# A change to a kernel

A Trainium2 kernel in Tile. Each change is traced through the code before it is run; then its result is given, and at the end why.

## The reference

~~~python
import jax, jax.numpy as jnp
from jax import lax
import numpy as np
D_MODEL = 1024
BATCH = 1
SEQ = 2048
DEPTH = 2
CHUNK = 64
MIX_WIDTH = D_MODEL
ATT_HEADS = 8
ATT_HEAD_DIM = 64
ATT_WIDTH = ATT_HEADS * ATT_HEAD_DIM
LEFT_CHUNKS = 8
BAND = (LEFT_CHUNKS + 1) * CHUNK
REL_CLIP = 256
RET_HEADS = 4
RET_HEAD_DIM = 128
RET_WIDTH = RET_HEADS * RET_HEAD_DIM
SPLIT_WIDTHS = (ATT_WIDTH, ATT_WIDTH, ATT_WIDTH, ATT_WIDTH,
                RET_WIDTH, RET_WIDTH, RET_WIDTH, RET_WIDTH)
IN_WIDTH = sum(SPLIT_WIDTHS)
EPS = 1e-6
ROPE_BASE = 10000.0
NEG_INF = -1e30
kernel_name = "hybrid_chunked_attn_retention"
def rms_norm(x, gain=None):
    xf = x.astype(jnp.float32)
    y = xf * lax.rsqrt(jnp.mean(xf * xf, axis=-1, keepdims=True) + EPS)
    if gain is not None:
        y = y * gain.astype(jnp.float32)
    return y.astype(x.dtype)
def rotary_tables(positions, dim):
    inv_freq = 1.0 / (ROPE_BASE ** jnp.linspace(0.0, 1.0, dim // 2, dtype=jnp.float32))
    ang = positions.astype(jnp.float32)[:, None] * inv_freq[None, :]
    return jnp.cos(ang), jnp.sin(ang)
def apply_rotary(t, cos, sin):
    t1, t2 = jnp.split(t, 2, axis=-1)
    c = cos[None, :, None, :]
    s = sin[None, :, None, :]
    return jnp.concatenate([t1 * c - t2 * s, t1 * s + t2 * c], axis=-1)
def chunked_rel_attention(q, k, v, rel_bias):
    b, s, h, dh = q.shape
    nc = s // CHUNK
    qc = q.astype(jnp.float32).reshape(b, nc, CHUNK, h, dh)
    pad = ((0, 0), (LEFT_CHUNKS * CHUNK, 0), (0, 0), (0, 0))
    kp = jnp.pad(k.astype(jnp.float32), pad).reshape(b, nc + LEFT_CHUNKS, CHUNK, h, dh)
    vp = jnp.pad(v.astype(jnp.float32), pad).reshape(b, nc + LEFT_CHUNKS, CHUNK, h, dh)
    kb = jnp.concatenate([kp[:, j:j + nc] for j in range(LEFT_CHUNKS + 1)], axis=2)
    vb = jnp.concatenate([vp[:, j:j + nc] for j in range(LEFT_CHUNKS + 1)], axis=2)
    scores = jnp.einsum("bnqhd,bnkhd->bnhqk", qc, kb) * (dh ** -0.5)
    q_off = jnp.arange(CHUNK)[:, None] + LEFT_CHUNKS * CHUNK
    k_off = jnp.arange(BAND)[None, :]
    dist = q_off - k_off
    bias = rel_bias.astype(jnp.float32)[:, jnp.clip(dist, -REL_CLIP, REL_CLIP) + REL_CLIP]
    key_pos = (jnp.arange(nc)[:, None] - LEFT_CHUNKS) * CHUNK + k_off
    valid = (key_pos >= 0)[None, :, None, None, :]
    scores = jnp.where(valid, scores + bias[None, None], NEG_INF)
    p = jax.nn.softmax(scores, axis=-1)
    out = jnp.einsum("bnhqk,bnkhd->bnqhd", p, vb)
    return out.reshape(b, s, h * dh)
def chunkwise_retention(q, k, v, cos, sin):
    b, s, h, dk = q.shape
    dv = v.shape[-1]
    nc = s // CHUNK
    q = apply_rotary(q.astype(jnp.float32), cos, sin)
    k = apply_rotary(k.astype(jnp.float32), cos, sin) * (dk ** -0.5)
    v = v.astype(jnp.float32)
    log_g = jnp.log1p(-jnp.exp2(-5.0 - jnp.arange(h, dtype=jnp.float32)))
    idx = jnp.arange(CHUNK, dtype=jnp.float32)
    intra_decay = jnp.exp(jnp.abs(idx[:, None] - idx[None, :])[None] * log_g[:, None, None])
    k_decay = jnp.exp((CHUNK - 1 - idx)[None, :] * log_g[:, None])
    q_decay = jnp.exp((idx + 1.0)[None, :] * log_g[:, None])
    chunk_decay = jnp.exp(CHUNK * log_g)
    qc = q.reshape(b, nc, CHUNK, h, dk)
    kc = k.reshape(b, nc, CHUNK, h, dk)
    vc = v.reshape(b, nc, CHUNK, h, dv)
    att = jnp.einsum("bnihd,bnjhd->bnhij", qc, kc) * intra_decay[None, None]
    o_intra = jnp.einsum("bnhij,bnjhe->bnihe", att, vc)
    kv = jnp.einsum("bnjhd,hj,bnjhe->bnhde", kc, k_decay, vc)
    def step(state, kv_n):
        return state * chunk_decay[None, :, None, None] + kv_n, state
    _, states = lax.scan(step, jnp.zeros((b, h, dk, dv), jnp.float32), jnp.moveaxis(kv, 1, 0))
    states = jnp.moveaxis(states, 0, 1)
    o_inter = jnp.einsum("bnihd,hi,bnhde->bnihe", qc, q_decay, states)
    o = rms_norm(o_intra + o_inter)
    return o.reshape(b, s, h * dv)
def hybrid_layer(x, norm_gain, w_in, w_out, rel_bias, cos, sin):
    b, s, _ = x.shape
    hn = rms_norm(x, norm_gain)
    proj = hn @ w_in.astype(hn.dtype)
    cuts = list(np.cumsum(SPLIT_WIDTHS)[:-1])
    aq, ak, av, ag, rq, rk, rv, rg = jnp.split(proj, cuts, axis=-1)
    ya = chunked_rel_attention(aq.reshape(b, s, ATT_HEADS, ATT_HEAD_DIM),
                               ak.reshape(b, s, ATT_HEADS, ATT_HEAD_DIM),
                               av.reshape(b, s, ATT_HEADS, ATT_HEAD_DIM), rel_bias)
    yr = chunkwise_retention(rq.reshape(b, s, RET_HEADS, RET_HEAD_DIM),
                             rk.reshape(b, s, RET_HEADS, RET_HEAD_DIM),
                             rv.reshape(b, s, RET_HEADS, RET_HEAD_DIM), cos, sin)
    y = jnp.concatenate([ya * jax.nn.silu(ag.astype(jnp.float32)),
                         yr * jax.nn.silu(rg.astype(jnp.float32))], axis=-1).astype(x.dtype)
    return x + y @ w_out.astype(x.dtype)
def setup_inputs(seed: int = 0) -> dict:
    key = jax.random.key(seed)
    kx, kg, ki, ko, kb, kf = jax.random.split(key, 6)
    x = jax.random.normal(kx, (BATCH, SEQ, D_MODEL), jnp.float32)
    positions = jnp.arange(SEQ, dtype=jnp.int32)
    norm_gain = 1.0 + 0.02 * jax.random.normal(kg, (DEPTH, D_MODEL), jnp.float32)
    w_in = jax.random.normal(ki, (DEPTH, D_MODEL, IN_WIDTH), jnp.float32) * D_MODEL ** -0.5
    w_out = jax.random.normal(ko, (DEPTH, MIX_WIDTH, D_MODEL), jnp.float32) * MIX_WIDTH ** -0.5
    rel_bias = 0.1 * jax.random.normal(kb, (DEPTH, ATT_HEADS, 2 * REL_CLIP + 1), jnp.float32)
    final_gain = 1.0 + 0.02 * jax.random.normal(kf, (D_MODEL,), jnp.float32)
    return {"x": x, "positions": positions, "norm_gain": norm_gain, "w_in": w_in,
            "w_out": w_out, "rel_bias": rel_bias, "final_gain": final_gain}
def reference(x, positions, norm_gain, w_in, w_out, rel_bias, final_gain):
    cos, sin = rotary_tables(positions, RET_HEAD_DIM)
    for layer in range(DEPTH):
        x = hybrid_layer(x, norm_gain[layer], w_in[layer], w_out[layer], rel_bias[layer], cos, sin)
    return rms_norm(x, final_gain)
_drawn_inputs = setup_inputs
def setup_inputs(seed=0):
    import zlib
    import numpy as np
    out = dict(_drawn_inputs(seed))
    spreads = {}
    factors = {'rel_bias': 8.0, 'final_gain': 2.703}
    for name, (base, spread) in spreads.items():
        noise = np.random.default_rng([zlib.crc32(name.encode()), seed]).standard_normal(out[name].shape)
        drawn = base * np.exp(spread * noise) if base else spread * noise
        out[name] = __import__('jax').numpy.asarray(drawn.astype(out[name].dtype))
    for name, factor in factors.items():
        out[name] = (out[name] * factor).astype(out[name].dtype)
    return out
~~~

## The kernel

This version passes the check below. Parts that the changes do not touch are left out, as marked.

~~~python
from contextlib import ExitStack
import concourse.bass as bass
import concourse.tile as tile
from concourse import mybir
from concourse.masks import make_identity
from concourse._compat import with_exitstack
F16 = mybir.dt.float16
BF16 = mybir.dt.bfloat16
F32 = mybir.dt.float32
I32 = mybir.dt.int32
AF = mybir.ActivationFunctionType
ALU = mybir.AluOpType
AX = mybir.AxisListType
PSUM = bass.MemoryType.PSUM
DRAM = bass.MemoryType.DRAM
P = 128
EPS = 1e-6
SQRT_HALF_PI = 1.5707963267948966
RELW = 767
NEG = -1e20
LN_PSC = 10 * 0.6931471805599453
@with_exitstack
def hybrid_trunk(ctx: ExitStack, tc: tile.TileContext, x, pos, gain, gcol, w_in, w_out, rel, fgain,
                 invf, dmask, dcol, out):
    nc = tc.nc
    SEQ, D = x.shape
    DEPTH = w_in.shape[0]
    KT = D // P
    NT = SEQ // P
    NS = SEQ // 512
    NSW = 4
    act, dve, pool, pe, sp = nc.scalar, nc.vector, nc.gpsimd, nc.tensor, nc.sync
    cp = ctx.enter_context(tc.tile_pool(name="cp", bufs=1))
    b1 = ctx.enter_context(tc.tile_pool(name="b1", bufs=1))
    b2 = ctx.enter_context(tc.tile_pool(name="b2", bufs=2))
    b3 = ctx.enter_context(tc.tile_pool(name="b3", bufs=3))
    hp = ctx.enter_context(tc.tile_pool(name="hp", bufs=NS))
    w4 = ctx.enter_context(tc.tile_pool(name="w4", bufs=5))
    gp = ctx.enter_context(tc.tile_pool(name="gp", bufs=5))
    dp = ctx.enter_context(tc.tile_pool(name="dp", bufs=1, space=DRAM))
    psD = ctx.enter_context(tc.tile_pool(name="psD", bufs=2, space=PSUM))
    psS = ctx.enter_context(tc.tile_pool(name="psS", bufs=1, space=PSUM))
    psR = ctx.enter_context(tc.tile_pool(name="psR", bufs=4, space=PSUM))
    warm = cp.tile([P, 1], F32, tag="warm", name="warm")
    pool.memset(warm, 0.0)
    act.activation(warm, warm, AF.Exp)
    ones = cp.tile([P, 1], BF16, tag="ones", name="ones")
    pool.memset(ones, 1.0)
    ident = cp.tile([P, P], F32, tag="ident", name="ident")
    make_identity(nc, ident)
    nident = cp.tile([P, P], BF16, tag="nident", name="nident")
    pool.tensor_scalar(nident, ident, -1.0, None, op0=ALU.mult)
    lnsc = cp.tile([P, 1], F32, tag="lnsc", name="lnsc")
    pool.memset(lnsc, LN_PSC)
    mhalf = cp.tile([P, 1], F32, tag="mhalf", name="mhalf")
    pool.memset(mhalf, -0.5)
    invf_sb = cp.tile([P, 1], F32, tag="invf", name="invf_sb")
    gsb = cp.tile([P, DEPTH * KT], F32, tag="gsb", name="gsb")
    msk = cp.tile([P, 4, P], F32, tag="msk", name="msk")
    dcs = cp.tile([P, 12], F32, tag="dcs", name="dcs")
    y_d = [dp.tile([P, D], F32, tag=f"y_d{t}", name=f"y_d{t}") for t in range(NT)]
    x_d = [dp.tile([P, D], F32, tag=f"x_d{t}", name=f"x_d{t}") for t in range(NT)]
    tab_d = [dp.tile([2, P, 512], F32, tag=f"tab{n}", name=f"tab{n}") for n in range(NS)]
    TWO_PI = 6.283185307179586
    P1 = TWO_PI * 4096.0
    PA, PB, PC, PD = 25600.0, 134.0, 1.921875, 84.0 / 16384.0
    PE_ = P1 - PA - PB - PC - PD
    QA = 6.28125
    QB = round((TWO_PI - QA) * 2.0 ** 21) / 2.0 ** 21
    QC = TWO_PI - QA - QB
    MAGIC = 12582912.0
    PI_CL = 3.14159250259399414
    def tables(ns, wks):
        for n, wk in zip(ns, wks):
            ang, k, r, k2 = (wk[:, i, :] for i in range(4))
            pi = k2.bitcast(I32)
            for hf in range(2):
                o = n * 512 + hf * 256
                sp.dma_start(pi[hf * 64:(hf + 1) * 64, :], pos[None, o:o + 256].to_broadcast([64, 256]))
            def mulsub(dst, kk, c):
                dve.scalar_tensor_tensor(out=dst, in0=kk, scalar=-c, in1=dst, op0=ALU.mult, op1=ALU.add)
            def rnd(dst, src, mul):
                dve.tensor_scalar(dst, src, mul, MAGIC, op0=ALU.mult, op1=ALU.add)
                dve.tensor_scalar(dst, dst, -MAGIC, None, op0=ALU.add)
            dve.tensor_copy(ang, pi)
            dve.tensor_scalar(ang, ang, invf_sb[:, 0:1], None, op0=ALU.mult)
            rnd(k, ang, 1.0 / P1)
            for c in (PA, PB, PC):
                mulsub(ang, k, c)
            yield
            dve.tensor_scalar(k2, k, -(PD + PE_), None, op0=ALU.mult)
            dve.tensor_tensor(k2, k2, ang, op=ALU.add)
            rnd(k2, k2, 1.0 / TWO_PI)
            mulsub(ang, k2, QA)
            mulsub(ang, k, PD)
            yield
            mulsub(ang, k2, QB)
            mulsub(ang, k, PE_)
            mulsub(ang, k2, QC)
            yield
            dve.tensor_scalar(ang, ang, PI_CL, -PI_CL, op0=ALU.min, op1=ALU.max)
            dve.tensor_scalar(k, ang, SQRT_HALF_PI, -TWO_PI, op0=ALU.is_gt, op1=ALU.mult)
            dve.tensor_tensor(k, k, ang, op=ALU.add)
            dve.tensor_scalar(k, k, SQRT_HALF_PI, PI_CL, op0=ALU.add, op1=ALU.min)
            yield
        for wk in wks:
            ang, k, r, k2 = (wk[:, i, :] for i in range(4))
            act.activation(r, ang, AF.Sin)
            act.activation(k2, k, AF.Sin)
            dve.tensor_scalar(ang, r, -1.0, None, op0=ALU.mult)
        yield
        for n, wk in zip(ns, wks):
            ang, k, r, k2 = (wk[:, i, :] for i in range(4))
            for hf in range(2):
                sl = slice(hf * 64, hf * 64 + 64)
                cs = slice(hf * 256, hf * 256 + 256)
                sp.dma_start(tab_d[n][0, 0:64, cs], k2[sl, :])
                sp.dma_start(tab_d[n][0, 64:128, cs], k2[sl, :])
                sp.dma_start(tab_d[n][1, 0:64, cs], ang[sl, :])
                sp.dma_start(tab_d[n][1, 64:128, cs], r[sl, :])
            yield
    class St:
        pass
    def pow2_scale(mx, lo, nm):
        e = b2.tile([P, 1], I32, tag="p2e", name=f"e{nm}")
        s = b2.tile([P, 1], I32, tag="p2s", name=f"s{nm}", bufs=8)
        i = b2.tile([P, 1], I32, tag="p2i", name=f"i{nm}", bufs=24)
        dve.tensor_scalar(mx, mx, lo, None, op0=ALU.max)
        dve.tensor_scalar(e, mx.bitcast(I32), 0x7F800000, None, op0=ALU.bitwise_and)
        dve.tensor_scalar(i, e, float(14 << 23), None, op0=ALU.subtract)
        dve.tensor_scalar(s, e, -1.0, float(268 << 23), op0=ALU.mult, op1=ALU.add)
        return s.bitcast(F32), i.bitcast(F32)
    def norm_scale(sq, nm, ig=None, k=14):
        e = b2.tile([P, 1], I32, tag="p2e", name=f"e{nm}")
        s = b2.tile([P, 1], I32, tag="p2s", name=f"s{nm}", bufs=8)
        i = b2.tile([P, 1], I32, tag="p2i", name=f"i{nm}", bufs=24)
        dve.tensor_scalar(e, sq.bitcast(I32), 24, 23, op0=ALU.logical_shift_right, op1=ALU.logical_shift_left)
        dve.tensor_scalar(s, e, -1.0, float((190 + k) << 23), op0=ALU.mult, op1=ALU.add)
        dve.tensor_scalar(i, e, float((64 - k) << 23), None, op0=ALU.add)
        if ig is not None:
            dve.tensor_tensor(i.bitcast(F32), i.bitcast(F32), ig, op=ALU.mult)
        return s.bitcast(F32), i.bitcast(F32)
    gains = {}
    def gain_load(l):
        g = gains[l]
        g.b = cp.tile([P, D], F32, tag="gb", name=f"gb{l}")
        sp.dma_start(g.b, gain[l:l + 1, :].to_broadcast([P, D]))
    def gain_scale(l):
        g = gains[l] = St()
        m = b2.tile([P, KT], F32, tag="gsq", name=f"gsq{l}")
        ss = b2.tile([P, 1], F32, tag="gss", name=f"gss{l}")
        gk = gsb[:, l * KT:(l + 1) * KT]
        dve.tensor_tensor_reduce(out=m, in0=gk, in1=gk, scale=1.0, scalar=0.0, op0=ALU.mult, op1=ALU.add, accum_out=ss)
        s_, i_ = norm_scale(allsum(lowp(ss, f"g{l}"), f"g{l}"), f"g{l}", None, -1)
        g.i = b2.tile([P, 1], F32, tag="gi", name=f"gi{l}")
        g.m = b2.tile([P, 1], F32, tag="gm", name=f"gm{l}")
        g.e = b2.tile([P, 1], F32, tag="ge", name=f"ge{l}")
        dve.tensor_copy(g.i, i_)
        dve.scalar_tensor_tensor(out=g.m, in0=g.i, scalar=2.0 ** -20 / D, in1=g.i, op0=ALU.mult, op1=ALU.mult)
        dve.scalar_tensor_tensor(out=g.e, in0=g.i, scalar=2.0 ** -20 * EPS, in1=g.i, op0=ALU.mult, op1=ALU.mult)
    def mul_cols(tag, a, b, c, nm, bufs=4):
        t_ = b2.tile([P, 1], F32, tag=tag, name=f"{tag}{nm}", bufs=bufs)
        if b is None:
            pool.tensor_scalar(t_, a, c, None, op0=ALU.mult)
        else:
            pool.tensor_scalar(t_, a, c, None, op0=ALU.mult)
            pool.tensor_tensor(t_, t_, b, op=ALU.mult)
        return t_
    hT = {}
    ring = {}
    def rms(xt, m, e, nm, junk, on_dve=False):
        ss = b2.tile([P, 1], F32, tag="ss", name=f"ss{nm}")
        if on_dve:
            dve.tensor_tensor_reduce(out=junk, in0=xt, in1=xt, scale=1.0, scalar=0.0, op0=ALU.mult, op1=ALU.add,
                                     accum_out=ss)
        else:
            act.activation(junk, xt, AF.Square, accum_out=ss)
        dve.tensor_scalar(ss, ss, m, e, op0=ALU.mult, op1=ALU.add)
        rs = b2.tile([P, 1], F32, tag="rs", name=f"rs{nm}")
        pool.tensor_tensor(rs, ss, mhalf, op=ALU.pow)
        return rs
    def norm(l, t, xt, sq_dve=False, mul_dve=False):
        n, a = divmod(t, 4)
        if a == 0:
            hT[l, n] = (hp.tile([P, KT, 512], F16, tag="hTh", name=f"hTh{l}_{n}"),
                        hp.tile([P, KT, 512], F16, tag="hTl", name=f"hTl{l}_{n}"))
        hh, hl = (h_[:, :, a * P:(a + 1) * P] for h_ in hT[l, n])
        nm = f"n{l}_{t}"
        rs = rms(xt if sq_dve else xt.rearrange("p (k c) -> p k c", c=P), gains[l].m, gains[l].e, nm,
                 psS.tile([P, D], F32, tag="S", name=f"pj{nm}") if sq_dve else hh, sq_dve)
# ... lines 191 to 193 left out
        else:
            act.activation(xt, xt, AF.Copy, scale=rs[:, 0:1])
            yield
            pool.tensor_tensor(xt, xt, gains[l].b, op=ALU.mult)
        yield
        transpose_split(xt, hh, hl, nm)
        yield
    def transpose_split(src, dh, dl, nm):
        for h in range(2):
            k0, k1 = h * KT // 2, (h + 1) * KT // 2
            pt = psR.tile([P, KT // 2, P], F32, tag="small", name=f"pt{nm}_{h}")
            for kt in range(k0, k1):
                pe.transpose(pt[:, kt - k0, :], src[:, kt * P:(kt + 1) * P], ident)
            act.activation(dh[:, k0:k1, :], pt, AF.Copy)
            dve.tensor_tensor(dl[:, k0:k1, :], pt, dh[:, k0:k1, :], op=ALU.subtract)
    TSEC = (0, 1, 4, 5)
    VSEC = (2, 6, 3, 7)
    def load_sec(src, nm, halves=False):
        v = src.rearrange("(k p) c -> p k c", p=P)
        if not halves:
            st = w4.tile([P, KT, P], F32, tag="w4", name=f"st{nm}")
            sp.dma_start(st, v)
            return [(st, 0, KT)]
        h = KT // 2
        st = [b2.tile([P, h, P], F32, tag=("rot2", "rot3")[i], name=f"st{nm}_{i}") for i in range(2)]
        for i in range(2):
            sp.dma_start(st[i], v[:, i * h:(i + 1) * h, :])
        return [(st[i], i * h, (i + 1) * h) for i in range(2)]
    def pin(ins):
        if ring.get("pin"):
            tc.keep_in_program_order(ins)
    def sumsq(sts, nm, dst):
        m1 = b2.tile([P, len(sts)], F32, tag="m1", name=f"m1{nm}", bufs=4)
        for i, (st, k0, k1) in enumerate(sts):
            pin(act.activation(st if dst is None else dst[:, k0:k1, :], st, AF.Square, accum_out=m1[:, i:i + 1]))
        if len(sts) == 2:
            dve.tensor_tensor(m1[:, 0:1], m1[:, 0:1], m1[:, 1:2], op=ALU.add)
        return m1[:, 0:1]
    def lowp(m1, nm):
        mb = b2.tile([P, 1], BF16, tag="mb", name=f"mb{nm}", bufs=4)
        dve.tensor_copy(mb, m1)
        return mb
    def allsum(mb, nm):
        ps = psR.tile([P, 512], F32, tag="small", name=f"ms{nm}")
        pe.matmul(ps[:, 0:1], ones.to_broadcast([P, P]), mb, start=True, stop=True)
        m2 = b2.tile([P, 1], F32, tag="m2", name=f"m2{nm}")
        dve.tensor_scalar(m2, ps[:, 0:1], 2.0 ** -60, None, op0=ALU.max)
        return m2
    def convert(sts, dh, dl, s_):
        for (st, k0, k1) in sts:
            pin(act.activation(dh[:, k0:k1, :], st, AF.Copy, scale=s_[:, 0:1]))
        yield
        for (st, k0, k1) in sts:
            pin(dve.scalar_tensor_tensor(out=dl[:, k0:k1, :], in0=st, scalar=s_[:, 0:1], in1=dh[:, k0:k1, :],
                                         op0=ALU.mult, op1=ALU.subtract))
        yield
    class Grp:
        tdone = 0
        vdone = 0
    class Sections:
        def __init__(self, l, s, g, halves=False):
            self.l, self.s, self.g, self.halves = l, s, g, halves
            self.nm = f"T{l}_{s}"
            self.sts, self.sq, self.iv, self.sv = [], [None] * 4, [None] * 4, [None] * 4
            g.h = b3.tile([P, 4, KT, P], F16, tag="wh", name=f"wh{self.nm}")
            g.l = b3.tile([P, 4, KT, P], F16, tag="wl", name=f"wl{self.nm}")
        def load(self, j):
            o = TSEC[j] * 512 + self.s * P
            self.sts.append(load_sec(w_in[self.l, :, o:o + P], f"{self.nm}{j}", self.halves))
        def square(self, j):
            nm = f"{self.nm}{j}"
            self.sq[j] = lowp(sumsq(self.sts[j], nm, self.g.h[:, j]), nm)
        def scale(self, j):
            nm = f"{self.nm}{j}"
            self.sv[j], self.iv[j] = norm_scale(allsum(self.sq[j], nm), nm, gains[self.l].i)
        def halves_(self, j):
            g, iv, nm = self.g, self.iv, self.nm
            yield from convert(self.sts[j], g.h[:, j], g.l[:, j], self.sv[j])
            g.tdone = j + 1
            if j == 1:
                g.c = mul_cols("c", iv[0], iv[1], 2.0 ** 9, nm)
            if j == 2:
                g.urq = mul_cols("urq", iv[2], None, 2.0 ** -10, nm)
            if j == 3:
                g.urk = mul_cols("urk", iv[3], None, 2.0 ** -10, nm)
    def prep_T(l, s, g, halves=False):
        w = Sections(l, s, g, halves)
        w.load(0)
        yield
        for j in range(4):
# ... lines 284 to 290 left out
            w.scale(j)
            yield from w.halves_(j)
    def prep_V(l, s, g):
        nm = f"V{l}_{s}"
        g.vh = b3.tile([P, KT, 512], F16, tag="wh", name=f"wh{nm}")
        g.vl = b3.tile([P, KT, 512], F16, tag="wl", name=f"wl{nm}")
        c0 = s * P
        sts = []
        def ld(j):
            o = VSEC[j] * 512 + c0
            sts.append(load_sec(w_in[l, :, o:o + P], f"{nm}{j}"))
        def cv(j, s_):
            return convert(sts[j], g.vh[:, :, j * P:(j + 1) * P], g.vl[:, :, j * P:(j + 1) * P], s_)
        ld(0)
        ld(1)
        yield
        iv = [None] * 3
        for j in range(2):
            yield
            m1 = lowp(sumsq(sts[j], f"{nm}{j}", g.vh[:, :, j * P:(j + 1) * P]), f"{nm}{j}")
            yield
            yield
            yield
            m = allsum(m1, f"{nm}{j}")
            sv, iv[j] = norm_scale(m, f"{nm}{j}", gains[l].i)
            yield from cv(j, sv)
            ld(2 + j)
        yield
        m2 = sumsq(sts[2], f"{nm}2", g.vh[:, :, 2 * P:3 * P])
        yield
        yield
        m3 = sumsq(sts[3], f"{nm}3", g.vh[:, :, 3 * P:4 * P])
        dve.tensor_tensor(m2, m2, m3, op=ALU.add)
        m2 = lowp(m2, f"{nm}2")
        yield
        yield
        yield
        m = allsum(m2, f"{nm}2")
        sv, iv[2] = norm_scale(m, f"{nm}2", gains[l].i)
        g.urv = mul_cols("urv", iv[1], None, 2.0 ** -10, nm)
        g.ugh = mul_cols("ugh", iv[2], None, 2.0 ** -11, nm)
        g.ka = mul_cols("ka", iv[0], iv[2], 2.0 ** -5, nm)
        gk = mul_cols("gqk", iv[2], dcs[:, 4 + s:5 + s], 2.0 ** -11, nm)
        dve.tensor_tensor(gk, gk, gk, op=ALU.mult)
        dve.reciprocal(gk, gk)
        g.ra = mul_cols("ra", gk, dcs[:, 8 + s:9 + s], 1.0, nm)
        g.re = mul_cols("re", gk, None, EPS, nm)
        yield from cv(2, sv)
        yield from cv(3, sv)
        g.vdone = 4
    def prep_Omax(l, go):
        nm = f"O{l}"
        mm = b2.tile([P, 1], F32, tag="omax", name=f"omax{nm}")
        st = load_sec(w_out[l, :, 0:P], f"{nm}m0")
        for j in range(KT):
# ... lines 346 to 351 left out
            else:
                dve.tensor_tensor(mm, mm, m1, op=ALU.add)
        mm = lowp(mm, nm)
        yield
        yield
        m = allsum(mm, nm)
        sv, iv = norm_scale(m, nm)
        go.os = b2.tile([P, 1], F32, tag="o_s", name=f"o_s{l}")
        go.oi = b2.tile([P, 1], F32, tag="o_i", name=f"o_i{l}")
        dve.tensor_copy(go.os, sv)
        dve.tensor_copy(go.oi, iv)
        yield
    def prep_O(l, c, g, go):
        nm = f"O{l}_{c}"
        g.vh = b3.tile([P, KT, 512], F16, tag="wh", name=f"wh{nm}")
        g.vl = b3.tile([P, KT, 512], F16, tag="wl", name=f"wl{nm}")
        sts = [load_sec(w_out[l, :, c * 512:c * 512 + P], f"{nm}0")]
        yield
        for j in range(4):
            if j < 3:
                o = c * 512 + (j + 1) * P
                sts.append(load_sec(w_out[l, :, o:o + P], f"{nm}{j + 1}"))
            yield from convert(sts[j], g.vh[:, :, j * P:(j + 1) * P], g.vl[:, :, j * P:(j + 1) * P], go.os)
    toep = {}
    def bias_scratch(l, s):
        for hh in range(2):
            h = 2 * s + hh
            d = dp.tile([P * RELW], F32, tag=f"toep{l}_{h}", name=f"toep{l}_{h}")
            sp.dma_start(d.rearrange("(p w) -> p w", w=RELW),
                         rel[l * 8 + h:l * 8 + h + 1, :].to_broadcast([P, RELW]))
            toep[l, h] = d
        yield
    def bias_tiles(l, s, g):
        g.bias = []
        for hh in range(2):
            h = 2 * s + hh
            bt = b3.tile([P, 640], F32, tag="bias", name=f"bias{l}_{h}")
            sp.dma_start(bt, toep[l, h][127:127 + P * (RELW - 1)].rearrange("(p w) -> p w", w=RELW - 1)[:, 0:640])
            pool.memset(bt[64:128, 0:64], NEG)
            pool.memset(bt[0:64, 576:640], NEG)
            g.bias.append(bt)
            yield
    pipe = []
    def flow(k):
        for p_ in list(pipe):
            if len(p_) == 3 - k:
                p_.pop(0)()
                if not p_:
                    pipe.remove(p_)
                break
    deferred = []
    def later(k, fn):
        deferred.append([k, fn])
    def tick():
        due = []
        for d in deferred:
            d[0] -= 1
            if d[0] <= 0:
                due.append(d)
        for d in due:
            deferred.remove(d)
            d[1]()
    def dense_T(l, s, n, g, st):
        hh, hl = hT[l, n]
        nm = f"{l}_{s}_{n}"
        st.tabc = b1.tile([P, 512], F32, tag="tabc", name=f"tabc{nm}")
        st.tabs = b1.tile([P, 512], F32, tag="tabs", name=f"tabs{nm}")
        def evacuate(j, ps):
            if j == 0:
                st.q = b2.tile([P, 2, 512], F16, tag="q", name=f"q{nm}")
                st.ql = b2.tile([P, 512], F16, tag="ql", name=f"ql{nm}")
                qh = b1.tile([P, 512], F16, tag="qh", name=f"qh{nm}")
                act.activation(qh, ps, AF.Copy, scale=2.0 ** -16)
                dve.scalar_tensor_tensor(out=st.ql, in0=ps, scalar=2.0 ** -16, in1=qh, op0=ALU.mult, op1=ALU.subtract)
                for hx in range(2):
                    for half in range(2):
                        sp.dma_start(st.q[half * 64:half * 64 + 64, hx, :], qh[hx * 64:hx * 64 + 64, :])
            elif j == 1:
                st.k = b3.tile([P, 2, 512], F16, tag="k", name=f"k{nm}")
                kh = b1.tile([P, 512], F16, tag="qh", name=f"kh{nm}")
                kl = b1.tile([P, 512], F16, tag="kl", name=f"kl{nm}")
                act.activation(kh, ps, AF.Copy, scale=2.0 ** -16)
                dve.scalar_tensor_tensor(out=kl, in0=ps, scalar=2.0 ** -16, in1=kh, op0=ALU.mult, op1=ALU.subtract)
                sp.dma_start(st.k[0:64, 0, :], kh[0:64, :])
                sp.dma_start(st.k[64:128, 1, :], kh[64:128, :])
                sp.dma_start(st.k[64:128, 0, :], kl[0:64, :])
                sp.dma_start(st.k[0:64, 1, :], kl[64:128, :])
            else:
                u = g.urq if j == 2 else g.urk
                raw = b1.tile([P, 512], F32, tag="raw", name=f"raw{nm}_{j}")
                swp = b1.tile([P, 512], F32, tag="swp", name=f"swp{nm}_{j}")
                rot = b2.tile([P, 512], F32, tag=f"rot{j}", name=f"rot{nm}_{j}")
                act.activation(raw, ps, AF.Copy, scale=u[:, 0:1])
                sp.dma_start(swp[0:64, :], raw[64:128, :])
                sp.dma_start(swp[64:128, :], raw[0:64, :])
                def mul(rot=rot, raw=raw, swp=swp):
                    pool.tensor_tensor(rot, raw, st.tabc, op=ALU.mult)
                    pool.tensor_tensor(swp, swp, st.tabs, op=ALU.mult)
                def add(rot=rot, swp=swp):
                    dve.tensor_tensor(rot, rot, swp, op=ALU.add)
                later(1, mul)
                later(3, add)
                if j == 2:
                    st.rq = rot
                else:
                    st.rk = rot
        first = (l, s, n) == (0, 0, 0)
        if first:
            ps = [psD.tile([P, 512], F32, tag="dense", name=f"dT{nm}_{j}") for j in range(2)]
# ... lines 461 to 465 left out
                        pe.matmul(ps[j][:, cs], w_[:, j, kt, :], h_[:, kt, cs], start=(m == 0), stop=(m == 23))
                        m += 1
                if a == 3:
                    evacuate(j, ps[j])
                yield
        for j in range(2 if first else 0, 4):
            if j == 2:
                sp.dma_start(st.tabc, tab_d[n][0])
                sp.dma_start(st.tabs, tab_d[n][1])
            ps = psD.tile([P, 512], F32, tag="dense", name=f"dT{nm}_{j}")
            while g.tdone <= j:
                pull(1)
            m = 0
            for kt in range(KT):
                for (w_, h_) in ((g.h, hh), (g.h, hl), (g.l, hh)):
# ... lines 481 to 486 left out
    def dense_V(l, s, n, g, st):
        hh, hl = hT[l, n]
        nm = f"{l}_{s}_{n}"
        st.vh = b3.tile([P, 4, 2, 65], F16, tag="vh", name=f"vh{nm}")
        st.vl = b3.tile([P, 4, 2, 65], F16, tag="vl", name=f"vl{nm}")
        pool.memset(st.vh[:, :, :, 64:65], 1.0)
        pool.memset(st.vl[:, :, :, 64:65], 0.0)
        st.rv, st.g = [], []
        while g.vdone < 4:
            pull(1)
        for a in range(4):
            ps = psD.tile([P, 512], F32, tag="dense", name=f"dV{nm}_{a}")
            m = 0
            for kt in range(KT):
                for (w_, h_) in ((g.vh, hh), (g.vl, hh), (g.vh, hl)):
                    pe.matmul(ps, h_[:, kt, a * P:(a + 1) * P], w_[:, kt, :], start=(m == 0), stop=(m == 23))
                    m += 1
                    if m in (8, 16):
                        yield
            rv = gp.tile([P, P], F32, tag="rv", name=f"rv{nm}_{a}")
            gt = gp.tile([P, 256], F32, tag="gt", name=f"gt{nm}_{a}")
            pv_ = ps[:, 0:P].rearrange("p (h d) -> p h d", h=2)
            vh_ = st.vh[:, a, :, 0:64]
            act.activation(vh_, pv_, AF.Copy, scale=2.0 ** -16)
            act.activation(gt, ps[:, 256:512], AF.Tanh, scale=g.ugh[:, 0:1])
            act.activation(rv, ps[:, P:256], AF.Copy, scale=g.urv[:, 0:1])
            dve.scalar_tensor_tensor(out=st.vl[:, a, :, 0:64], in0=pv_, scalar=2.0 ** -16, in1=vh_,
                                     op0=ALU.mult, op1=ALU.subtract)
            dve.scalar_tensor_tensor(out=gt, in0=gt, scalar=1.0, in1=ps[:, 256:512], op0=ALU.add, op1=ALU.mult)
            st.rv.append(rv)
            st.g.append(gt)
            yield
    def attention(l, s, n, g, st, prev):
# ... lines 520 to 524 left out
        def key_tile(u, b):
            tk = 4 * n + u.a - b
            return (st if tk // 4 == n else prev), tk % 4
        def qk(a, hx):
            u = St()
# ... lines 530 to 532 left out
            S = psS.tile([P, 8, P], F32, tag="S", name=f"S{u.nm}")
            cs = slice(a * P, (a + 1) * P)
            r = slice(hx * 64, hx * 64 + 64)
            for b in range(u.nb):
                q_, a_ = key_tile(u, b)
                pe.matmul(S[:, b, :], q_.k[:, hx, a_ * P:(a_ + 1) * P], st.q[:, hx, cs], start=True, stop=False)
                pe.matmul(S[:, b, :], q_.k[r, hx, a_ * P:(a_ + 1) * P], st.ql[r, cs], start=False, stop=True)
            u.t = b2.tile([P, 5, P], F32, tag="sc", name=f"sc{u.nm}")
            dve.scalar_tensor_tensor(out=u.t[:, 0:u.nb], in0=S[:, 0:u.nb], scalar=g.c[:, 0:1],
                                     in1=g.bias[hx].rearrange("p (b q) -> p b q", q=P)[:, 0:u.nb],
                                     op0=ALU.mult, op1=ALU.add)
            u.bm = b1.tile([P, P], F32, tag="bm", name=f"bm{u.nm}")
            dve.tensor_reduce(u.bm, u.t[:, 0:u.nb].rearrange("p b q -> p q b"), axis=AX.X, op=ALU.max)
            return u
        def mx(u):
            sm = psR.tile([P, 512], F32, tag="small", name=f"sm{u.nm}")
            pe.transpose(sm[:, 0:P], u.bm, ident)
            m = b2.tile([P, 1], F32, tag="mq", name=f"mq{u.nm}")
            dve.tensor_reduce(m, sm[:, 0:P], axis=AX.X, op=ALU.max)
            u.mh = b2.tile([P, 1], BF16, tag="mh", name=f"mh{u.nm}")
            u.ml = b2.tile([P, 1], BF16, tag="ml", name=f"ml{u.nm}")
            dve.tensor_copy(u.mh, m)
            dve.tensor_tensor(u.ml, m, u.mh, op=ALU.subtract)
        def rep(u):
            sm = psR.tile([P, 512], F32, tag="small", name=f"mr{u.nm}")
            pe.matmul(sm[:, 0:P], u.mh.to_broadcast([P, P]), nident, start=True, stop=False)
            pe.matmul(sm[:, 0:P], u.ml.to_broadcast([P, P]), nident, start=False, stop=True)
            v = u.t[:, 0:u.nb]
            dve.tensor_tensor(v, v, sm[:, None, 0:P].to_broadcast([P, u.nb, P]), op=ALU.add)
            act.activation(v, v, AF.Exp, bias=lnsc[:, 0:1])
            u.ph = b2.tile([P, 5, P], F16, tag="ph", name=f"ph{u.nm}")
            u.pl = b2.tile([P, 5, P], F16, tag="pl", name=f"pl{u.nm}")
            act.activation(u.ph[:, 0:u.nb], v, AF.Copy)
            pool.tensor_tensor(u.pl[:, 0:u.nb], v, u.ph[:, 0:u.nb], op=ALU.subtract)
        def pv(u):
            t = 4 * n + u.a
            o = psR.tile([P, 512], F32, tag="small", name=f"o{u.nm}")
# ... lines 570 to 575 left out
            rl = b2.tile([P, 1], F32, tag="rl", name=f"rl{u.nm}")
            dve.reciprocal(rl, o[:, 64:65])
            dve.tensor_tensor(rl, rl, g.ka, op=ALU.mult)
            if u.hx == 0:
                ya[u.a] = b2.tile([P, P], F32, tag="ya", name=f"ya{u.nm}")
# ... lines 581 to 600 left out
    def retention(l, s, n, g, st):
        for a in range(4):
# ... lines 603 to 606 left out
            r1 = psR.tile([P, 512], F32, tag="small", name=f"r1{nm}")
            pe.matmul(r1[:, 0:P], st.rk[:, cs], st.rq[:, cs], start=True, stop=True)
            dT = b1.tile([P, P], F32, tag="dT", name=f"dT{nm}")
            if not last:
                pe.transpose(r1[:, P:2 * P], st.rk[:, cs], ident)
                kt_ = b1.tile([P, P], F32, tag="ktok", name=f"ktok{nm}")
# ... lines 613 to 615 left out
            r2 = psR.tile([P, 512], F32, tag="small", name=f"r2{nm}")
# ... lines 617 to 619 left out
            if not last:
                pe.matmul(r2[:, P:2 * P], kt_, st.rv[a], start=True, stop=True)
                ns = b2.tile([P, P], F32, tag="state", name=f"state{nm}")
# ... lines 623 to 628 left out
            ss = b2.tile([P, 1], F32, tag="rss", name=f"rss{nm}")
# ... lines 630 to 632 left out
            def fin(t=t, a=a, r2=r2, ss=ss, nm=nm):
                y = b1.tile([P, P], F32, tag="yr", name=f"yr{nm}")
                dve.scalar_tensor_tensor(out=y, in0=r2[:, 0:P], scalar=ss[:, 0:1], in1=st.g[a][:, P:256],
                                         op0=ALU.mult, op1=ALU.mult)
                sp.dma_start(y_d[t][:, 512 + s * P:512 + (s + 1) * P], y)
            later(1, fin)
            yield
    def y_load(l, t):
        u = St()
        u.nm = f"y{l}_{t}"
        u.t = t
        u.y = w4.tile([P, D], F32, tag="w4", name=f"yy{u.nm}")
        sp.dma_start(u.y, y_d[t])
        return u
    def x_load(l, u):
        u.x = w4.tile([P, D], F32, tag="w4", name=f"xx{u.nm}")
        sp.dma_start(u.x, x[u.t * P:(u.t + 1) * P, :] if l == 0 else x_d[u.t])
    def y_scale(u, go):
        m = b2.tile([P, 1], F32, tag="ym", name=f"ym{u.nm}")
        dve.tensor_reduce(m, u.y, axis=AX.X, op=ALU.max, apply_absolute_value=True)
        sy, iy = pow2_scale(m, 2.0 ** -80, u.nm)
        act.activation(u.y, u.y, AF.Copy, scale=sy[:, 0:1])
        u.sc = b2.tile([P, 1], F32, tag="osc", name=f"osc{u.nm}", bufs=4)
        dve.tensor_tensor(u.sc, iy, go.oi, op=ALU.mult)
    def y_split(u):
        u.h = b1.tile([P, KT, P], F16, tag=("raw", "tabc")[u.t % 2], name=f"yh{u.nm}")
        u.lo = b1.tile([P, KT, P], F16, tag=("swp", "tabs")[u.t % 2], name=f"yl{u.nm}")
        transpose_split(u.y, u.h, u.lo, u.nm)
    def final(t, xt):
        junk = psS.tile([P, D], F32, tag="S", name=f"fj{t}")
        rs = rms(xt, 1.0 / D, EPS, f"f{t}", junk)
        yield
        dve.scalar_tensor_tensor(out=xt, in0=xt, scalar=rs[:, 0:1], in1=ring["fg"], op0=ALU.mult, op1=ALU.mult)
        sp.dma_start(out[t * P:(t + 1) * P, :], xt)
        yield
        yield
    def wout_first(l, go, us):
        us.append(y_load(l, 0))
        x_load(l, us[0])
        us.append(y_load(l, 1))
        for _ in range(3):
            yield
        y_scale(us[0], go)
        yield
        yield
        y_split(us[0])
        y_scale(us[1], go)
        yield
    def wout(l, go, gc, us):
        pnorm = None
        for t in range(NT):
            u = us[t]
            for i in range(6):
                c = i // 3
                if ring["att_done"] and i % 3 == 1:
                    flow(2)
                    flow(1)
                if i in (1, 2, 3, 5) and pnorm is not None:
                    next(pnorm, None)
                if i == 1 and t + 1 < NT:
                    x_load(l, us[t + 1])
                if i == 3 and t + 1 < NT:
                    y_split(us[t + 1])
                    if t + 2 < NT:
                        us.append(y_load(l, t + 2))
                if i == 5 and t + 2 < NT:
                    y_scale(us[t + 2], go)
                if i % 3 == 0:
                    ps = psD.tile([P, 512], F32, tag="dense", name=f"dO{l}_{t}_{c}")
                for m in range(8 * (i % 3), 8 * (i % 3) + 8):
                    kt, w = divmod(m, 3)
                    h_, w_ = ((u.h, gc[c].vh), (u.h, gc[c].vl), (u.lo, gc[c].vh))[w]
                    pe.matmul(ps, h_[:, kt, :], w_[:, kt, :], start=(m == 0), stop=(m == 23))
                if i % 3 == 2:
                    xs = u.x[:, c * 512:(c + 1) * 512]
                    dve.scalar_tensor_tensor(out=xs, in0=ps, scalar=u.sc[:, 0:1], in1=xs, op0=ALU.mult, op1=ALU.add)
                if i < 5:
                    yield
# ... lines 711 to 715 left out
            yield
        if pnorm is not None:
            for _ in pnorm:
                pass
        yield
    bg = []
    def push(gen, steps):
        bg.append([gen, steps])
    def pull(k):
        for _ in range(k):
            while bg:
                try:
                    next(bg[0][0])
                    bg[0][1] -= 1
                    break
                except StopIteration:
                    bg.pop(0)
    def drain(gen):
        for _ in gen:
            pass
    groups = {}
    def grp(l, s):
        if (l, s) not in groups:
            groups[l, s] = Grp()
        return groups[l, s]
    def run(gen, att, thirds):
        left = thirds
        for _ in gen:
            tick()
            if att[0] is not None and next(att[0], att) is att:
                att[0] = None
            ring["att_done"] = att[0] is None
            todo = sum(max(b[1], 0) for b in bg)
            if todo == 0 and bg:
                todo = 1
            if bg:
                pull(min(-(-todo // max(left, 1)), todo))
            left -= 1
    def norms_from_input(ts):
        xt = {}
        def ld(t):
            if t in ts:
                xt[t] = w4.tile([P, D], F32, tag="w4", name=f"xin{t}")
                sp.dma_start(xt[t], x[t * P:(t + 1) * P, :])
        ld(ts[0])
        yield
        for t in ts:
            ld(t + 1)
            yield
            yield from norm(0, t, xt[t], False, True)
    xa = b3.tile([P, 2, D], F32, tag="wh", name="xa")
    xb = b3.tile([P, 2, D], F32, tag="wl", name="xb")
    xs0 = [xa[:, 0, :], xa[:, 1, :], xb[:, 0, :], xb[:, 1, :]]
    states = {}
    st0 = states[0, 0, 0] = St()
    g00 = grp(0, 0)
    W = Sections(0, 0, g00)
    def x_in(t):
        sp.dma_start(xs0[t], x[t * P:(t + 1) * P, :])
    def go_on(*gens):
        for g_ in gens:
            next(g_, None)
    x_in(0)
    sp.dma_start(gsb, gcol)
    W.load(0)
    gain_scale(0)
    gain_load(0)
    x_in(1)
    W.load(1)
    x_in(2)
# ... lines 786 to 790 left out
    sp.dma_start(dcs, dcol)
    nx = [norm(0, t, xs0[t], t % 2 == 0, True) for t in range(4)]
    hv = [W.halves_(j) for j in range(4)]
    go_on(nx[0])
    W.square(0)
    go_on(nx[0])
    W.scale(0)
    go_on(hv[0], nx[0], nx[1], hv[0])
    d0 = dense_T(0, 0, 0, g00, st0)
    go_on(d0, nx[1])
    W.square(1)
    go_on(nx[2], nx[1], d0)
    W.scale(1)
    go_on(hv[1], nx[2], hv[1], hv[1], nx[3])
    t0 = tables([0], [xs0[0].rearrange("p (k c) -> p k c", c=256)])
    W.square(2)
    go_on(d0, d0, nx[2], nx[3])
    W.scale(2)
    go_on(hv[2], d0, d0, hv[2], hv[2], nx[3])
    W.square(3)
    go_on(d0, d0)
    W.scale(3)
    go_on(hv[3], hv[3], hv[3])
    go_on(t0, t0, t0, t0, t0, t0)
    for l in range(1, DEPTH):
        gain_scale(l)
    push(prep_V(0, 0, g00), 23)
    push(bias_scratch(0, 0), 1)
    push(bias_tiles(0, 0, g00), 2)
    push(tables(range(1, NS), [xt_.rearrange("p (k c) -> p k c", c=256) for xt_ in xs0[1:NS]]), 4 * (NS - 1) + 1 + NS - 1)
    att = [None]
    for l in range(DEPTH):
        gO = [Grp(), Grp()]
        go = Grp()
        for s in range(NSW):
            g = grp(l, s)
            for n in range(NS):
                first = (l, s, n) == (0, 0, 0)
                ring["pin"] = (l, s, n) >= (9, 9, 9)
                if not first:
                    st = St()
                    states[l, s, n] = st
                    dT = dense_T(l, s, n, g, st)
                else:
                    st, dT = st0, d0
                if n == 0 and not first:
                    push(bias_scratch(l, s), 1)
                    push(bias_tiles(l, s, g), 2)
                if (l, s) == (0, 0):
                    if n + 1 < NS:
                        push(norms_from_input(range(4 * n + 4, 4 * n + 8)), 21)
                if n == min(1, NS - 1):
                    if s + 1 < NSW:
                        push(prep_T(l, s + 1, grp(l, s + 1)), 25)
                    else:
                        push(prep_O(l, 0, gO[0], go), 9)
                if n == NS - 1 and s == 1 and l + 1 < DEPTH:
                    gain_load(l + 1)
                if n == min(2, NS - 1) and s == 0:
                    push(prep_Omax(l, go), 11)
                run(dT, att, 13 if n == 0 else 24)
                if n == NS - 1:
                    if s + 1 < NSW:
                        push(prep_V(l, s + 1, grp(l, s + 1)), 23)
                    else:
                        push(prep_O(l, 1, gO[1], go), 9)
                if n == NS - 1 and s == NSW - 1:
                    us = []
                    push(wout_first(l, go, us), 6)
                run(dense_V(l, s, n, g, st), att, 24 if n == NS - 1 and s < NSW - 1 else 12)
                if att[0] is not None:
                    drain(att[0])
                att = [attention(l, s, n, g, st, states.get((l, s, n - 1)))]
        pull(1000)
        if l + 1 == DEPTH:
            ring["fg"] = b3.tile([P, D], F32, tag="wh", name="fg")
# ... lines 867 to 869 left out
        if l + 1 < DEPTH:
            push(prep_T(l + 1, 0, grp(l + 1, 0), True), 21)
        run((next(wo) for _ in range(6 * NT - 30 - 6)), att, 6 * NT - 30 - 6)
        pull(1000)
        if l + 1 < DEPTH:
            pV = prep_V(l + 1, 0, grp(l + 1, 0))
            next(pV)
        run(wo, att, 6)
        if l + 1 < DEPTH:
            push(pV, 22)
def _consts():
    import numpy as np
# ... lines 882 to 893 left out
    for h in range(4):
# ... lines 895 to 898 left out
        dcol[:, 8 + h] = g[h] ** (2.0 * (p + 1.0)) / 128.0
    return invf, dmask.astype(np.float32), dcol.astype(np.float32)
def arrays_of(inputs):
    import numpy as np
# ... lines 903 to 905 left out
    dep, d = a["gain"].shape
    a["gcol"] = np.ascontiguousarray(a["gain"].reshape(dep, d // 128, 128).transpose(2, 0, 1).reshape(128, -1))
    a["w_in"] = np.ascontiguousarray(inputs["w_in"])
    a["w_out"] = np.ascontiguousarray(inputs["w_out"])
# ... lines 910 to 914 left out
def kernel(**inputs):
# ... lines 916 to 922 left out
    for name, a in arrays_of(inputs).items():
        arrays[f"in_{name}_dram"] = a
        args.append(nc.dram_tensor(f"in_{name}_dram", a.shape, _mybir.dt.from_np(a.dtype), kind="ExternalInput").ap())
    shape = arrays["in_x_dram"].shape
    args.append(nc.dram_tensor("out_0_dram", shape, _mybir.dt.from_np(_np.dtype("float32")), kind="ExternalOutput").ap())
# ... lines 928 to 932 left out
~~~

## The check

Each version is built for the chip and then run in the instruction-level simulator with its race detector on. The run must end, and the outputs must be finite and agree with the reference within bounds. A version can fail by a data race, a semaphore race, a deadlock, NaN or inf, wrong values, a read of memory that it has not written, or a refusal by the build. The simulator fills memory that was never written with NaN and refuses most reads of bytes that still belong to an earlier tile. Tile gives a tile its slot at its first write; tiles of one tag take their slots in the order in which the code first writes them, while other ready work may be reordered; a deadlock over slots is found when the kernel is built. The race detector takes semaphore waits and drains, with what follows from them, as order. Queue order serves between TensorE's matmuls and transposes, except in the row-tile case below; on another engine it does not order a compute instruction's write after an earlier compute instruction's read, whatever the distance. It also counts as data races, when nothing orders them, two engines on one PSUM bank and 32-partition quadrant, reads included; two matmuls from different row tiles of one tiling mode into one bank and quadrant; and two Pool instructions in which different Q7 cores both read or both write the same 16 partitions, the cores being counted from each operand's start partition. A wait on an engine's compute instruction covers its earlier compute instructions. Most reads of SBUF or PSUM bytes last written under another tensor's name are refused, padding included.

## Change 1, to the kernel above

~~~diff
--- before.py
+++ after.py
@@ -239,10 +239,16 @@
         m2 = b2.tile([P, 1], F32, tag="m2", name=f"m2{nm}")
         dve.tensor_scalar(m2, ps[:, 0:1], 2.0 ** -60, None, op0=ALU.max)
         return m2
-    def convert(sts, dh, dl, s_):
+    def convert(sts, dh, dl, s_, on_pool=False):
         for (st, k0, k1) in sts:
             pin(act.activation(dh[:, k0:k1, :], st, AF.Copy, scale=s_[:, 0:1]))
         yield
+        if on_pool:
+            for (st, k0, k1) in sts:
+                pool.tensor_scalar(st, st, s_[:, 0:1], None, op0=ALU.mult)
+                pool.tensor_tensor(dl[:, k0:k1, :], st, dh[:, k0:k1, :], op=ALU.subtract)
+            yield
+            return
         for (st, k0, k1) in sts:
             pin(dve.scalar_tensor_tensor(out=dl[:, k0:k1, :], in0=st, scalar=s_[:, 0:1], in1=dh[:, k0:k1, :],
                                          op0=ALU.mult, op1=ALU.subtract))
@@ -268,7 +274,7 @@
             self.sv[j], self.iv[j] = norm_scale(allsum(self.sq[j], nm), nm, gains[self.l].i)
         def halves_(self, j):
             g, iv, nm = self.g, self.iv, self.nm
-            yield from convert(self.sts[j], g.h[:, j], g.l[:, j], self.sv[j])
+            yield from convert(self.sts[j], g.h[:, j], g.l[:, j], self.sv[j], (self.l, self.s, j) in ((0, 0, 3),))
             g.tdone = j + 1
             if j == 1:
                 g.c = mul_cols("c", iv[0], iv[1], 2.0 ** 9, nm)
@@ -300,7 +306,8 @@
             o = VSEC[j] * 512 + c0
             sts.append(load_sec(w_in[l, :, o:o + P], f"{nm}{j}"))
         def cv(j, s_):
-            return convert(sts[j], g.vh[:, :, j * P:(j + 1) * P], g.vl[:, :, j * P:(j + 1) * P], s_)
+            return convert(sts[j], g.vh[:, :, j * P:(j + 1) * P], g.vl[:, :, j * P:(j + 1) * P], s_,
+                           (l, s, j) in ())
         ld(0)
         ld(1)
         yield
@@ -775,8 +782,8 @@
     def go_on(*gens):
         for g_ in gens:
             next(g_, None)
+    sp.dma_start(gsb, gcol)
     x_in(0)
-    sp.dma_start(gsb, gcol)
     W.load(0)
     gain_scale(0)
     gain_load(0)
@@ -811,13 +818,12 @@
     go_on(d0, d0)
     W.scale(3)
     go_on(hv[3], hv[3], hv[3])
-    go_on(t0, t0, t0, t0, t0, t0)
     for l in range(1, DEPTH):
         gain_scale(l)
+    push(t0, 6)
     push(prep_V(0, 0, g00), 23)
     push(bias_scratch(0, 0), 1)
     push(bias_tiles(0, 0, g00), 2)
-    push(tables(range(1, NS), [xt_.rearrange("p (k c) -> p k c", c=256) for xt_ in xs0[1:NS]]), 4 * (NS - 1) + 1 + NS - 1)
     att = [None]
     for l in range(DEPTH):
         gO = [Grp(), Grp()]
@@ -837,6 +843,8 @@
                     push(bias_scratch(l, s), 1)
                     push(bias_tiles(l, s, g), 2)
                 if (l, s) == (0, 0):
+                    if n > 0:
+                        push(tables([n], [xs0[n].rearrange("p (k c) -> p k c", c=256)]), 6)
                     if n + 1 < NS:
                         push(norms_from_input(range(4 * n + 4, 4 * n + 8)), 21)
                 if n == min(1, NS - 1):
~~~

### Trace

1. The diff, hunk by hunk.
- `convert` gains `on_pool`. The low half is then made by `pool.tensor_scalar` in place on `st`, followed by `pool.tensor_tensor` into `dl`. It touches tags "w4", "wh" and "wl".
- `halves_` passes `on_pool` true only for (l, s, j) = (0, 0, 3).
- `cv` passes `(l, s, j) in ()`, which is always false.
- `sp.dma_start(gsb, gcol)` moves ahead of `x_in(0)`.
- `go_on(t0, ...)` with six advances is removed and `push(t0, 6)` is added. The joint `push(tables(range(1, NS), ...))` is removed.
- In the main loop, `push(tables([n], [xs0[n]...]), 6)` is added for (l, s) = (0, 0) and n > 0. It touches `xa`, `xb` and `tab_d[n]`.

2. Are the Pool operands legal? `st` is F32 [128, 8, 128] in SBUF, `s_[:, 0:1]` is a [128, 1] F32 view in SBUF, and `dh` and `dl` are F16 in SBUF. No PSUM operand reaches Pool, and the Trainium skill's PSUM page forbids only that. All operands start at partition 0, so each Q7 core rereads only its own 16 partitions.

3. Does the in-place write to `st` spoil another reader? The ACT copy `act.activation(dh..., st, AF.Copy, scale=s_)` reads the unscaled `st` and is traced first, so Tile orders the Pool write after it. `square(3)` read `st` earlier and is ordered the same way. `dl` becomes `st*s_ - dh`, the former value, and the scale is a power of two, so rounding is unchanged.

4. Do the yields still match? The Pool branch yields once after `dh` and once after `dl`, two in all, as the other branch does. `go_on(hv[3], hv[3], hv[3])` reaches `g.tdone = 4` on the third advance and then makes `g.urk`. `iv[3]` was set by `W.scale(3)`. This part holds.

5. The `gsb` move: `gsb` is written by one DMA and first read in `gain_scale(0)`, still later in the code. Tile supplies the wait, so only the load order on SP differs.

6. Who writes `tab_d[0]`, and when? The only writers are the four DMAs per half in `tables`, such as `sp.dma_start(tab_d[n][0, 0:64, cs], k2[sl, :])`. They sit after the Sin step. For one n the generator yields four times in the first loop, once after Sin, and once after the DMAs. The DMAs are therefore traced on the sixth advance of `t0`. Before the change, the six advances in `go_on(t0, ...)` put them ahead of the main loop.

7. Who reads `tab_d[0]`, and when? `dense_T` with n = 0 holds
`if j == 2: sp.dma_start(st.tabc, tab_d[n][0])`
ahead of `while g.tdone <= j`. How far has `d0` got by then? Its advances are `go_on(d0, nx[1])` for 1, `go_on(nx[2], nx[1], d0)` for 2, `go_on(d0, d0, nx[2], nx[3])` for 4, the `hv[2]` line for 6, and `go_on(d0, d0)` for 8.

8. The first phase of `d0` is partly left out. The printed end shows `if a == 3: evacuate(j, ps[j])` and a `yield` for each (a, j) pair. With two PSUM tiles (`for j in range(2)`) and four column blocks, that is eight yields. The matmul stop at m = 23 for each (j, cs) fits one full accumulation per yield. Eight advances thus leave `d0` at the last yield of this phase. The next advance enters `for j in range(2 if first else 0, 4)` at j = 2 and issues the two table loads at once.

9. Can `t0` run before that ninth advance? After `push(t0, 6)` come pushes only. In the main loop at (0, 0, 0), `first` is true, so the bias pushes are skipped. The new `if n > 0` is false, and norms are pushed. Then `run(dT, att, 13)` is called. Its body is `for _ in gen:` with `tick()` and `pull(...)` inside, so the generator advances before the first `pull`. `t0` has had zero advances when `d0` traces `sp.dma_start(st.tabc, tab_d[0][0])` and the load of `st.tabs`.

10. Would Tile still order the load after the table write? Its dependencies come from the access history at trace time. A read traced before any write of `tab_d0` has no producer to wait on. The later table DMAs are at most held after that read, the wrong way round. The load therefore takes DRAM that this kernel never wrote. The NaN fill would pass through `mul` (`pool.tensor_tensor(rot, raw, st.tabc, ...)`) into `st.rq` and `st.rk`.

11. Does the count in step 8 leave a margin? The first pull makes ceil((6+23+1+2+21)/13) = 5 advances, so `t0` would need two passes of `run` before the load. The printed loop leaves none, because the load follows the eighth yield directly.

12. The remaining n: at n = 1 the queue holds the new tables (6), norms (21) and prep_T (25), assuming earlier items have drained. That makes about 3 advances per pass. The tables finish after two passes, while j = 2 is reached on the seventh advance. The order there is right, and n = 2 and n = 3 have similar slack.

13. Slots: `xb` (tag "wl") now stays live until `tables([3])` is traced at n = 3, while `prep_T(0, 1)` wants a fourth "wl" tile at n = 1. Its slot comes from `xb` or from `g.l` of (0, 0). Could that close a cycle? Its "w4" loads may hold up the norms of tiles 12 to 15, but the tables in `xb` need neither "w4" nor "wl", so they can run and free `xb`. No cycle appears in the printed lines, though this is a weaker place.

14. Weighing: the Pool branch, the `gsb` move and the later tables hold. The slot pressure on "wl" is only a possible fault. The load of `tab_d[0]` traced before its only writers is certain from the printed loop and is met early. The forecast is a read of memory never written. A secondary chance is that the same read shows as NaN or as a build-time complaint about an unallocated tile.

Verdict before the run: it reads memory that it has not written, or goes out of bounds (chance of passing: 5 in 100).

### Result

The version produced NaN or inf.

~~~text
NonfiniteError: tab0_139 has 65536 nan elements, 100%
~~~

## Trying a fix

Steps 6 to 10 found it: `tab0_139`, with 65536 NaN elements, 100%, matches one [128, 512] plane of `tab_d[0]`, read at `j == 2` while `t0` is only queued. The repair must advance the queue until table `n` is written, as `g.tdone` does for weights.

~~~diff
--- before.py
+++ after.py
@@ -119,4 +119,5 @@
                 sp.dma_start(tab_d[n][1, 0:64, cs], ang[sl, :])
                 sp.dma_start(tab_d[n][1, 64:128, cs], r[sl, :])
+            ring["tab"] = n
             yield
     class St:
@@ -478,4 +479,6 @@
         for j in range(2 if first else 0, 4):
             if j == 2:
+                while ring.get("tab", -1) < n:
+                    pull(1)
                 sp.dma_start(st.tabc, tab_d[n][0])
                 sp.dma_start(st.tabs, tab_d[n][1])
~~~

The ninth advance of `d0` now pulls `t0` six times first, so both plane loads follow their eight table DMAs in the code and Tile orders them. Later n get the same guard, and their tables are queued before `run`, so the loop ends. The remaining risk is the longer life of `xb` under tag "wl"; `tables([3])` needs neither "wl" nor "w4" slots, so a cycle seems unlikely. Chance of passing: 85 in 100.

The patched version passed the check.

The pass confirms that the guard puts the writes of `tab_d[0]` ahead of both loads; the patched version was not run on a chip. It cures the fault. At n = 0 it gives up the spreading of `t0`: all six advances are traced together in the ninth advance of `d0`. The same lines guard every later n, so no other place needs mending. The Pool branch and the `gsb` move were not tested alone.

## Why change 1 failed

The rule: Tile orders a read only after writes traced before it, and `push` traces nothing; only `pull` or a direct advance does. It comes from the code's trace order, with the simulator's NaN fill showing the breach. In the passing kernel the six advances in `go_on(t0, t0, t0, t0, t0, t0)` protected these lines.

A chip would be harmed too: the load has no wait on the table writes, so retention would rotate with stale DRAM bytes (not run on a chip).

The trace in hindsight. Steps 7 to 9 decided it. Recounting agrees: 1, 2, 4, 6 and 8 advances of `d0`, six needed for `t0`, and 53 queued steps over 13 give 5 pulls. Step 10 named the NaN fill; the run stopped on the table read itself, ahead of `mul`. Step 14 put the unwritten read first and NaN second; the message reports it as NaN. Step 8 leans on the left-out loop head, and step 12 on left-out yields for "the seventh advance" and on an assumed drained queue. The patched version keeps the extended life of `xb` and the Pool branch, so the slot doubt of step 13 ends there for the check. Step 12 is wrong on its own count that n = 3 has "similar slack" to n = 1. With the queue drained, only the six table steps are pushed there, and `run` with 24 pulls one per pass. The sixth pull therefore comes just before the seventh advance, with no pass to spare, against four at n = 1. The run does not settle whether these margins would have held, as the `while` on `ring["tab"]` guards every n.

To carry over. When a generator that writes a scratch tile is moved from direct advances to a background queue, count the advances of its reader up to the first read and confirm that a pull reaches the write before it in trace order.
